# A change to a kernel

A Trainium2 kernel in raw Bass. Each change is traced through the code before it is run; then its result is given, and at the end why.

## The inputs

From the reference program:

~~~python
D_MODEL = 1024
BATCH = 1
SEQ = 512
DEPTH = 1
HEAD_DIM = 64
A_HEADS = 8
A_WIDTH = A_HEADS * HEAD_DIM
DECAY_LORA = 64
ICLR_LORA = 64
GATE_LORA = 160
GN_EPS = 64e-5
B_HEADS = 8
B_WIDTH = B_HEADS * HEAD_DIM
MOBA_BLOCK = 256
MOBA_TOP_K = 3
MOBA_Q_CHUNK = 16
FFN_HIDDEN = ((8 * D_MODEL // 3 + 255) // 256) * 256
RMS_EPS = 1e-6
SHIFT_WIDTH = 3 * A_WIDTH + DECAY_LORA + ICLR_LORA + GATE_LORA
PROJ_WIDTH = SHIFT_WIDTH + 3 * B_WIDTH + 2 * D_MODEL
kernel_name = "hybrid_rwkv7_moba_gated_block"
_drawn_inputs = setup_inputs
def setup_inputs(seed: int = 0) -> dict:
    key = jax.random.key(seed)
    ks = jax.random.split(key, 22)
    L = DEPTH
    f32 = jnp.float32
    def nrm(k, shape, scale):
        return jax.random.normal(k, shape, f32) * scale
    return {
        "x": nrm(ks[0], (BATCH, SEQ, D_MODEL), 1.0),
        "norm_mix_g": 1.0 + nrm(ks[1], (L, D_MODEL), 0.02),
        "w_in": nrm(ks[2], (L, D_MODEL, PROJ_WIDTH), D_MODEL ** -0.5),
        "mu_shift": jax.random.uniform(ks[3], (L, SHIFT_WIDTH), f32),
        "w0": jax.random.uniform(ks[4], (L, A_WIDTH), f32, -6.0, 0.0),
        "w_decay_up": nrm(ks[5], (L, DECAY_LORA, A_WIDTH), 0.5 * DECAY_LORA ** -0.5),
        "a0": nrm(ks[6], (L, A_WIDTH), 0.5),
        "w_iclr_up": nrm(ks[7], (L, ICLR_LORA, A_WIDTH), ICLR_LORA ** -0.5),
        "w_gate_up": nrm(ks[8], (L, GATE_LORA, A_WIDTH), GATE_LORA ** -0.5),
        "k_k": 0.85 + nrm(ks[9], (L, A_WIDTH), 0.05),
        "k_a": 1.0 + nrm(ks[10], (L, A_WIDTH), 0.05),
        "r_k": nrm(ks[11], (L, A_HEADS, HEAD_DIM), 0.1),
        "ln_x_w": 1.0 + nrm(ks[12], (L, A_WIDTH), 0.02),
        "ln_x_b": nrm(ks[13], (L, A_WIDTH), 0.02),
        "w_up_a": nrm(ks[14], (L, A_WIDTH, D_MODEL), A_WIDTH ** -0.5),
        "w_up_b": nrm(ks[15], (L, B_WIDTH, D_MODEL), B_WIDTH ** -0.5),
        "w_o": nrm(ks[16], (L, D_MODEL, D_MODEL), D_MODEL ** -0.5),
        "norm_ffn_g": 1.0 + nrm(ks[17], (L, D_MODEL), 0.02),
        "w_ffn_in": nrm(ks[18], (L, D_MODEL, 2 * FFN_HIDDEN), D_MODEL ** -0.5),
        "w_ffn_out": nrm(ks[19], (L, FFN_HIDDEN, D_MODEL), FFN_HIDDEN ** -0.5),
        "norm_final_g": 1.0 + nrm(ks[20], (D_MODEL,), 0.02),
    }
def setup_inputs(seed=0):
    import zlib
    import numpy as np
    out = dict(_drawn_inputs(seed))
    spreads = {}
    factors = {'norm_mix_g': 3.801,
     'w_decay_up': 7.212,
     'k_k': 27.079,
     'k_a': 3.041,
     'ln_x_w': 61.998,
     'ln_x_b': 59.278,
     'norm_ffn_g': 11.659,
     'norm_final_g': 8.763}
    for name, (base, spread) in spreads.items():
        noise = np.random.default_rng([zlib.crc32(name.encode()), seed]).standard_normal(out[name].shape)
        drawn = base * np.exp(spread * noise) if base else spread * noise
        out[name] = __import__('jax').numpy.asarray(drawn.astype(out[name].dtype))
    for name, factor in factors.items():
        out[name] = (out[name] * factor).astype(out[name].dtype)
    return out
~~~

## The kernel

This version passes the check below. Parts that the changes do not touch are left out, as marked.

~~~python
from contextlib import ExitStack
import concourse.bass as bass
from concourse import mybir
F32 = mybir.dt.float32
F32R = mybir.dt.float32r
U32 = mybir.dt.uint32
ALU = mybir.AluOpType
ACT = mybir.ActivationFunctionType
AX = mybir.AxisListType
P = 128
D = 1024
T = 512
KD = D // P
TT = T // P
HD = 64
# ... lines 16 to 18 left out
GL = 160
GH = GL // 2
F = 2816
FT = F // P
# ... lines 23 to 28 left out
C_WD, C_GD = 1536, 1664
C_Q = 1824
C_KB, C_VB = C_Q + 512, C_Q + 1024
C_GA = C_Q + 1536
C_GB = C_GA + D
U_LORA = 0
U_RKV = 3
U_QK = 15
U_VB = 23
U_GATE = 27
U_UP = 43
U_WO = 51
U_FI = 59
# ... lines 42 to 47 stand in the diff
NSPL = 2
PC = {}
_at = 0
for _n, _k in (("mu", 12), ("mu_wa", 1), ("mu_g", 2), ("w0", 4), ("a0", 4), ("k_k", 4), ("k_a", 4),
               ("r_k", 4), ("ln_w", 4), ("ln_b", 4), ("g_mix", 8), ("g_ffn", 8)):
    PC[_n] = (_at, _k)
    _at += _k
NPAR = _at
def build(nc, x, norm_mix_g, w_in, mu_shift, w0, w_decay_up, a0, w_iclr_up, w_gate_up, k_k, k_a, r_k,
          ln_x_w, ln_x_b, w_up_a, w_up_b, w_o, norm_ffn_g, w_ffn_in, w_ffn_out, norm_final_g, out):
    xd = x[0].rearrange("(t p) d -> p t d", p=P)
    outd = out[0].rearrange("(t p) d -> p t d", p=P)
    w_in, w_up_a, w_up_b, w_o = w_in[0], w_up_a[0], w_up_b[0], w_o[0]
    w_ffn_in, w_ffn_out = w_ffn_in[0], w_ffn_out[0]
    with ExitStack() as ctx:
        at = [(nc.sbuf_base + 31) // 32 * 32]
        top = [0]
        def sb(name, shape, dt=F32):
            t = nc.alloc_sbuf_tensor_at(name, shape, dt, offset=at[0])
            n = 4
            for s in shape[1:]:
                n *= s
            at[0] += (n + 31) // 32 * 32
            top[0] = max(top[0], at[0])
            assert at[0] <= nc.sbuf_usable_end, (name, at[0])
            return t
        def sem(name):
            return ctx.enter_context(nc.semaphore(name))
        PS = ctx.enter_context(nc.psum_tensor("PS", [P, 8, 512], F32))
        ident = sb("ident", [P, P])
        blk1 = sb("blk1", [P, P])
        par = sb("par", [P, NPAR])
        qk_dram = nc.dram_tensor("qk_scratch", (2 * NP_, P, T), F32).ap()
        omka = sb("omka", [P, 4])
        hT_hi = sb("hT_hi", [P, KD, T], F32R)
        hT_lo = sb("hT_lo", [P, KD, T], F32R)
        wraw = sb("wraw", [P, NRAW, 1024])
        w_hi = sb("w_hi", [P, NSPL, 1024], F32R)
# ... lines 86 to 91 stand in the diff
        mixers = at[0]
        at[0] = base
# ... lines 94 to 98 left out
        stage = sb("stage", [P, 2, NP_, T])
        at[0] = mixers
        xt = sb("xt", [P, TT, D])
        xn = sb("xn", [P, TT, D])
        junk = sb("junk", [P, D])
        prow = sb("prow", [P, P])
# ... lines 105 to 171 left out
        mixT_hi = sb("mixT_hi", [P, KD, T], F32R)
        mixT_lo = sb("mixT_lo", [P, KD, T], F32R)
        gmul = sb("gmul", [P, 2, 2, T])
        msum = sb("msum", [P, 2, T])
        at[0] = base
        act_hi = sb("act_hi", [P, FT, T], F32R)
        act_lo = sb("act_lo", [P, FT, T], F32R)
        x2 = sb("x2", [P, TT, D])
        at_gates = at[0]
        sgf = sb("sgf", [P, 2, T])
        gact = sb("gact", [P, 2, T])
        prod = sb("prod", [P, 2, T])
        at[0] = at_gates
        gates = sb("gates", [P, KD, 2, T])
# ... lines 186 to 203 stand in the diff
        par_T = sem("par_T")
        par_ready = sem("par_ready")
# ... lines 206 to 210 left out
        xn_ready = sem("xn_ready")
# ... lines 212 to 289 left out
        sgate_ready = sem("sgate_ready")
        gmul_ready = sem("gmul_ready")
# ... lines 292 to 297 stand in the diff
        gact_ready = sem("gact_ready")
        prod_ready = sem("prod_ready")
        acthi_ready = sem("acthi_ready")
        actlo_ready = sem("actlo_ready")
        zT_ready = sem("zT_ready")
        z_T = sem("z_T")
# ... lines 304 to 310 stand in the diff
        def wide(col, n=P):
            return col.unsqueeze(2).to_broadcast([P, col.shape[1], n])
# ... lines 313 to 316 left out
        def unit_width(u):
            return KD * GH if isinstance(u, int) and u in (U_LORA + 1, U_LORA + 2) else 1024
        def shift_bank(u):
# ... lines 320 to 325 stand in the diff
            def start_unit(u, fourth):
                slot = fourth % NRAW
                if not isinstance(u, int) or u >= NRAW:
                    sp.wait_ge(w_lo_ready, u - NRAW + 1)
                return slot
            def load_cols(u, fourth, w, c0, n=P, k0=0):
                slot = start_unit(u, fourth)
                dst = wraw[:, slot, 0:8 * n].rearrange("p (k c) -> p k c", k=8)
                src = w.rearrange("(k p) c -> p k c", p=P)
                for h in range(2):
                    sp.dma_start(dst[:, 4 * h:4 * h + 4, :], src[:, 4 * h:4 * h + 4, bass.ds(c0, n)])\
                      .then_inc(w_loaded[slot], 16)
            def load_rows(u, fourth, w, r0):
                slot = start_unit(u, fourth)
                for h in range(2):
                    sp.dma_start(wraw[:, slot, 512 * h:512 * h + 512],
# ... lines 342 to 347 stand in the diff
            load_cols(U_RKV, U_RKV, w_in, RKV_TILE[0] * P)
            sp.wait_ge(xT_ready, KD)
            sp.dma_start(wupda[0:HD, :], w_decay_up[0]).then_inc(lora_w_loaded, 16)
            sp.dma_start(wupda[HD:P, :], w_iclr_up[0]).then_inc(lora_w_loaded, 16)
            sp.dma_start(wupg[:], w_gate_up[0].rearrange("(h p) c -> p h c", p=GH)).then_inc(lora_w_loaded, 16)
            for j in range(1, 12):
                load_cols(U_RKV + j, U_RKV + j, w_in, RKV_TILE[j] * P)
            def store_qk(n):
                sp.wait_ge(fill_ready, n + 1)
                sp.dma_start(qk_dram[n].rearrange("p (a b) -> p a b", a=NP_), stage[:, n % 2, :, T - P:T])\
                  .then_inc(qk_stored[n % 2], 16)
            for n in range(2 * NP_):
                u = U_QK + n
                load_cols(u, u, w_in, (C_KB if n % 2 else C_Q) + P * (n // 2))
                if n >= 4:
                    store_qk(n - 4)
            for j in range(4):
                u = U_VB + j
                slot = start_unit(u, u)
                for h in range(2):
                    sp.dma_start(wraw[:, slot, 512 * h:512 * h + 512],
# ... lines 369 to 389 stand in the diff
                    dst = wraw[:, slot, :].rearrange("p (k c) -> p k c", k=8)
                    for h, w in enumerate((w_up_a, w_up_b)):
                        sp.dma_start(dst[:, 4 * h:4 * h + 4, :],
                                     w.rearrange("(k p) c -> p k c", p=P)[:, :, bass.ds((4 * i + m) * P, P)])\
                          .then_inc(w_loaded[slot], 16)
            for k in range(KD):
                load_rows(U_WO + k, U_WO + k, w_o, P * k)
            with sp.Fori(0, FT // 2) as i:
                for j in range(2):
                    u = U_FI + 4 * i + 2 * j
                    f = U_FI + 2 * j
                    load_cols(u, f, w_ffn_in, (2 * i + j) * P)
                    load_cols(u + 1, f + 1, w_ffn_in, F + (2 * i + j) * P)
            load_rows(U_FO, U_FO, w_ffn_out, 0)
            with sp.Fori(0, (FT - 2) // 4) as i:
# ... lines 405 to 417 stand in the diff
            def link(ins):
# ... lines 419 to 434 stand in the diff
            link(pool.memset(blk1[:], 0.0))
            pool.memset(blk1[0:HD, 0:HD], 1.0)
            link(pool.memset(blk1[HD:P, HD:P], 1.0))
            pool.memset(ss[:, 2, :], 0.0).then_inc(consts, 1)
            pool.memset(raw[:, :, 0:1], 0.0).then_inc(zeros_ready, 1)
            pool.wait_ge(xT_ready, KD)
            pool.wait_ge(par_ready, 1)
# ... lines 442 to 472 left out
            def keys(c):
# ... lines 474 to 478 left out
                link(pool.tensor_tensor(kk[:], kc, wide(pc("k_k")), ALU.mult))
                pool.tensor_tensor(sq[:], kk[:], kk[:], ALU.mult).then_inc(kkf_sq, 1)
            def factors(c):
# ... lines 482 to 485 left out
                link(pool.tensor_tensor(kp[:], aT[:], wide(pc("k_a")), ALU.mult))
# ... lines 487 to 499 left out
                pool.tensor_tensor(Kt[:], kp[:], En[:], ALU.mult).then_inc(B_K_ready, 1)
# ... lines 501 to 505 left out
                pool.tensor_tensor(kkE_R[:, par_, :, 1, :], r_c, Ep[:], ALU.mult).then_inc(kkE_R_ready, 1)
# ... lines 507 to 515 left out
                pool.tensor_tensor(rk[:], rk[:], wide(pc("r_k")), ALU.mult).then_inc(rk_ready, 1)
# ... lines 517 to 523 left out
            def after_y(c):
# ... lines 525 to 527 left out
                pool.tensor_tensor(ysq, yc[:], yc[:], ALU.mult).then_inc(ysq_ready, 1)
            def after_y2(c):
                pool.wait_ge(yrstd_ready, c + 1)
                pool.tensor_tensor(yT[:].rearrange("p i (two d) -> p two i d", two=2),
                                   yc[:].rearrange("p (two i) d -> p two i d", two=2),
                                   wide(yvar[:], HD).rearrange("p (two i) d -> p two i d", two=2),
                                   ALU.mult).then_inc(yn_ready, 1)
            def after_y3(c):
# ... lines 536 to 539 left out
                pool.tensor_tensor(yT[:], yT[:], gsb[:], ALU.mult).then_inc(ya_ready, 1)
# ... lines 541 to 561 left out
            pool.tensor_scalar(alibi[:, 0, :], dist[:], 0.5, None, ALU.mult).then_inc(alibi_ready, 1)
            pool.tensor_scalar(alibi[:, 1, :], dist[:], 0.25, None, ALU.mult).then_inc(alibi_ready, 1)
# ... lines 564 to 573 left out
        def _(act):
            def split_hi(u, fourth):
                s = fourth % NRAW
                act.wait_ge(w_loaded[s], (u - fourth % NRAW) // NRAW * 32 + 32 if isinstance(u, int)
                            else (u - s) * (32 // NRAW) + 32)
                if not isinstance(u, int) or u >= NSPL:
# ... lines 580 to 599 stand in the diff
                for k in range(KD):
                    act.wait_ge(xT_ready, which * KD + k + 1)
                    if which == 0 and k == 0:
                        act.wait_ge(par_ready, 1)
                    act.activation(hT_hi[:, k, :], PS[:, k, :], ACT.Copy, scale=pc(name, k, 1))\
                       .then_inc(hhi_ready, 1)
            h_hi(0, "g_mix")
            def raw_tile(u):
                act.wait_ge(w_used, u + 1)
                if u >= 2:
                    act.wait_ge(mixed_ready, u - 1)
                act.activation(raw[:, u % 2, 1:T + 1], PS[:, shift_bank(u), :], ACT.Copy).then_inc(raw_ready, 1)
            def lora_inputs():
# ... lines 613 to 615 left out
                act.activation(gdT[:], lmix[0:GH, 1:3, :], ACT.Sigmoid).then_inc(lora_ready, 1)
# ... lines 617 to 641 left out
            def norms(c):
                act.wait_ge(nrm2_ready, c + 1)
                act.activation(rinv[:], rinv[:], ACT.Sqrt).then_inc(nrm_ready, 1)
            def tokens(c):
                for i, (dst, bank) in enumerate(((V_tok, 2), (B_tok, 3), (K_tok, 0))):
# ... lines 647 to 650 left out
                    act.activation(dst[:], PS[:, bank, :], ACT.Copy).then_inc(tok_ready, 1)
# ... lines 652 to 677 left out
            def ystd(c):
                act.wait_ge(yvar_ready, c + 1)
                act.activation(yvar[:], yvar[:], ACT.Sqrt).then_inc(ystd_ready, 1)
# ... lines 681 to 705 left out
            def fill_out(n):
                act.wait_ge(w_used, U_QK + n + 1)
                if n >= 2:
                    act.wait_ge(qk_stored[n % 2], 16 * (n // 2))
                act.activation(stage[:, n % 2, :, T - P:T], cols(1, "p (a b) -> p a b", b=P), ACT.Copy,
# ... lines 711 to 719 stand in the diff
                merge(c, 0, 0)
                merge(c, 0, 1)
                if more:
# ... lines 723 to 725 left out
                if more:
# ... lines 727 to 733 left out
                if more:
                    exps(c + 1)
                for li in range(4, 6):
# ... lines 737 to 748 stand in the diff
            split_hi(U_VB + 3, U_VB + 3)
            ya_hi(TT - 1)
            for j in range(2, 4):
                split_hi(U_VB + j + 2, U_VB + j + 2)
            act.wait_ge(yalo_ready, TT)
            act.wait_ge(w_used, U_VB + 4)
            for t in range(TT):
                act.activation(V_b[:, t, :], PS[:, VB_BANK[t], :], ACT.Copy).then_inc(vb_ready, 1)
            def probs(h, t):
# ... lines 758 to 762 left out
                act.activation(Pr[:, k % 2, 0:n], sc[:, k % 2, 0:n], ACT.Exp, bias=nmax[:, h % 2, t:t + 1],
                               scale=-1.0, accum_out=rsum[:, h % 2, t:t + 1]).then_inc(Pr_ready, 1)
# ... lines 765 to 790 left out
            for k in range(KD):
                act.activation(gates[:, k], gates[:, k], ACT.Sigmoid).then_inc(sgate_ready, 1)
                split_hi(U_UP + k + 2, U_UP + k + 2)
                if k:
                    mix_hi(k - 1)
# ... lines 796 to 804 stand in the diff
                    u = U_FI + 4 * i + 2 * j
                    f = U_FI + 2 * j
                    split_hi(u + 2, f + 2)
                    act.wait_ge(w_used, u + 1)
                    act.activation(sgf[:, j, :], PS[:, 2 * j, :], ACT.Sigmoid).then_inc(sgf_ready, 1)
                    split_hi(u + 3, f + 3)
                    act.wait_ge(prod_ready, 2 * i + j + 3)
                    act.activation(act_hi[:, bass.ds(2 * i + j, 1), :], prod[:, j:j + 1, :], ACT.Copy)\
                       .then_inc(acthi_ready, 1)
# ... lines 814 to 822 stand in the diff
        @block.vector
        def _(dve):
# ... lines 825 to 829 left out
            def split_lo(u, fourth):
                s, q = fourth % NRAW, fourth % NSPL
                dve.wait_ge(w_hi_ready, u + 1)
                n = unit_width(u)
                dve.tensor_tensor(w_lo[:, q, 0:n], wraw[:, s, 0:n], w_hi[:, q, 0:n].bitcast(F32), ALU.subtract)\
                   .then_inc(w_lo_ready, 1)
            def mean_square(which, t):
                k = which * TT + t
# ... lines 838 to 865 stand in the diff
            def shift(u):
                np_, j = P, u % 2
                if u == U_LORA:
                    dst, mu = lmix[:, 0, :], pc("mu_wa")
                elif u < U_RKV:
                    np_ = GH
                    dst, mu = lmix[0:GH, u, :], par[0:GH, PC["mu_g"][0] + u - 1:PC["mu_g"][0] + u]
                else:
                    tile = RKV_TILE[u - U_RKV]
                    dst, mu = rkvT[:, tile, :], pc("mu", tile, 1)
# ... lines 876 to 879 left out
                dve.scalar_tensor_tensor(out=dst, in0=rawd[0:np_, j, :], scalar=mu, in1=raw[0:np_, j, 1:T + 1],
                                         op0=ALU.mult, op1=ALU.add).then_inc(mixed_ready, 1)
# ... lines 882 to 897 left out
            def scores(c):
                for q in range(10):
# ... lines 900 to 903 left out
                    if q < 2:
                        dst = M_ts[:, 4 * odd:4 * odd + 4, :]
                        mask = m_st[:].unsqueeze(1).to_broadcast([P, 4, P])
                        src = cols(q % 4, "p (h t) -> p h t", h=4)
                    else:
                        h = 4 * odd + 2 * ((q - 2) % 4 // 2)
                        dst = (MT_rb if q < 6 else LK_rk)[:, h:h + 2]
                        mask = m_si[:].unsqueeze(1).to_broadcast([P, 2, 2, P])
                        src = cols(q % 4, "p (h k t) -> p h k t", h=2, k=2)
                    dve.copy_predicated(out=dst, mask=mask.bitcast(U32), data=src).then_inc(score_ready, 1)
# ... lines 914 to 924 left out
            def merge(c, li, half):
# ... lines 926 to 928 left out
                if li < 5:
                    dve.tensor_tensor(PR[:, half], w, lmask[:, li + 1, :].unsqueeze(1).to_broadcast([P, 4, P]),
                                      ALU.mult).then_inc(pr_ready, 1)
# ... lines 932 to 939 left out
            def bonus(c):
# ... lines 941 to 943 left out
                dve.tensor_tensor(bonv[:], cols(2, "p (a b) -> p a b", b=P), rkvT[:, 8:12, c * P:(c + 1) * P],
                                  ALU.mult).then_inc(bonv_ready, 1)
            def state(c):
                src = PS[:, 0, 0:256].rearrange("p (a d) -> p a d", d=HD)
                dve.wait_ge(s_mm, c + 1)
                dve.wait_ge(gg_ready, c + 1)
                if c:
                    link(dve.tensor_tensor(S_tmp[:], src, S_sb[:], ALU.add))
                    dve.wait_ge(y_mm, c + 1)
                    dve.tensor_tensor(S_sb[:], S_tmp[:], wide(gg[:], HD), ALU.mult).then_inc(S_ready, 1)
                else:
                    dve.tensor_tensor(S_sb[:], src, wide(gg[:], HD), ALU.mult).then_inc(S_ready, 1)
            def y_centre(c):
# ... lines 957 to 962 left out
                dve.scalar_tensor_tensor(out=yc[:].rearrange("p (a b) d -> p a b d", a=2),
                                         in0=wide(ysum[:], HD).rearrange("p (a b) d -> p a b d", a=2),
                                         scalar=-1.0 / HD, in1=y.rearrange("p a (b d) -> p a b d", d=HD),
                                         op0=ALU.mult, op1=ALU.add).then_inc(yc_ready, 1)
            def y_var(c):
                dve.wait_ge(ysq_ready, c + 1)
                link(dve.tensor_reduce(yvar[:], ysq, AX.X, ALU.add))
                dve.tensor_scalar(yvar[:], yvar[:], 1.0 / HD, GN_EPS, ALU.mult, ALU.add).then_inc(yvar_ready, 1)
# ... lines 971 to 979 left out
            for u in range(N_SHIFT):
                split_lo(u + 2, u + 2)
# ... lines 982 to 987 left out
                if u == 10:
# ... lines 989 to 1001 stand in the diff
                    key_norm(c + 1)
# ... lines 1003 to 1005 left out
                if more:
# ... lines 1007 to 1010 left out
                    ya_lo(c - 1)
# ... lines 1012 to 1026 stand in the diff
            ya_lo(TT - 1)
            for j in range(2, 4):
                split_lo(U_VB + j + 2, U_VB + j + 2)
            def score_bias(h, t):
# ... lines 1031 to 1036 left out
                dve.tensor_tensor_reduce(sc[:, k % 2, 0:w], PS[:, 2 + k % 2, 0:w], alibi[:, h % 2, T - w:T],
                                         1.0, 3e38, ALU.add, ALU.min, nmax[:, h % 2, t:t + 1]).then_inc(sc_ready, 1)
            def attn_out(h):
# ... lines 1040 to 1045 left out
                dve.tensor_tensor(O_sb[:, :, HD * (h % 2):HD * (h % 2) + HD],
                                  PS[:, 6, 0:256].rearrange("p (t d) -> p t d", d=HD), wide(rrec[:, h % 2, :], HD),
                                  ALU.mult).then_inc(O_ready, 1)
# ... lines 1049 to 1055 left out
            for h in range(NH):
                p = h // 2
                for t in range(TT):
# ... lines 1059 to 1061 left out
                    if t % 2:
                        gate_half = TT * h + t
                        split_lo(U_GATE + gate_half // 2 + 2, U_GATE + gate_half // 2 + 2)
                        dve.wait_ge(w_used, U_GATE + gate_half // 2 + 1)
# ... lines 1066 to 1074 left out
            dve.memset(ss[:, 0, 0:1], 0.0).then_inc(gmul_ready, 2)
# ... lines 1076 to 1079 left out
            for k in range(KD):
                split_lo(U_UP + k + 2, U_UP + k + 2)
                dve.wait_ge(sgate_ready, k + 1)
                dve.wait_ge(w_used, U_UP + k + 1)
                dve.tensor_tensor(gmul[:, k % 2], gates[:, k], PS[:, 2 * (k % 2):2 * (k % 2) + 2, :], ALU.mult)\
# ... lines 1085 to 1087 left out
            mix_lo(KD - 1)
            for k in range(KD):
# ... lines 1090 to 1103 stand in the diff
                    u = U_FI + 4 * i + 2 * j
                    f = U_FI + 2 * j
                    k = 2 * i + j
                    split_lo(u + 2, f + 2)
                    dve.wait_ge(sgf_ready, k + 1)
                    dve.tensor_tensor(gact[:, j, :], sgf[:, j, :], PS[:, 2 * j, :], ALU.mult).then_inc(gact_ready, 1)
                    split_lo(u + 3, f + 3)
                    dve.wait_ge(gact_ready, k + 1)
                    dve.wait_ge(w_used, u + 2)
                    dve.tensor_tensor(prod[:, j, :], gact[:, j, :], PS[:, 2 * j + 1, :], ALU.mult)\
                       .then_inc(prod_ready, 1)
                    dve.wait_ge(acthi_ready, k + 1)
                    dve.tensor_tensor(act_lo[:, bass.ds(k, 1), :], prod[:, j:j + 1, :],
                                      act_hi[:, bass.ds(k, 1), :].bitcast(F32), ALU.subtract)\
                       .then_inc(actlo_ready, 1)
# ... lines 1119 to 1140 stand in the diff
                pe.matmul(out_, a_hi, b_hi, start=start, stop=False)
                pe.matmul(out_, a_hi, b_lo, start=False, stop=False)
                return pe.matmul(out_, a_lo, b_hi, start=False, stop=stop)
            def project(u, fourth, bank, width=P, act_=(hT_hi, hT_lo), k0=0, nk=KD, fresh=None):
                q = fourth % NSPL
                for k in range(nk):
                    if fresh is not None:
                        pe.wait_ge(hlo_ready, fresh + k + 1)
                    w = slice((k0 + k) * width, (k0 + k + 1) * width)
                    ins = three(PS[0:width, bank, :], w_hi[:, q, w], w_lo[:, q, w], act_[0][:, k, :],
                                act_[1][:, k, :], k == 0, k == nk - 1)
# ... lines 1152 to 1169 stand in the diff
                    pe.wait_ge(tok_ready, 3 * c)
                else:
# ... lines 1172 to 1213 left out
            def tokens(c):
                cs = slice(c * P, (c + 1) * P)
                for i, (bank, sd) in enumerate(((2, 7), (3, 8), (0, 9))):
                    pe.wait_ge(score_ready, 10 * c + sd)
                    for p in range(NP_):
                        src = (rkvT[:, 8 + p, cs], Bt[:, p, :], Kt[:, p, :])[i]
# ... lines 1220 to 1258 left out
            def fill(c, i, k0, nk):
# ... lines 1260 to 1269 left out
                if k == KD - 1:
                    ins.then_inc(w_used, 1)
# ... lines 1272 to 1342 left out
            for u in range(N_SHIFT):
# ... lines 1344 to 1346 left out
                project(u, u, shift_bank(u), GH if u in (U_LORA + 1, U_LORA + 2) else P, fresh=0 if u == 0 else None)\
                    .then_inc(w_used, 1)
# ... lines 1349 to 1355 left out
            for c in range(TT):
                more = c + 1 < TT
# ... lines 1358 to 1378 left out
            for j in range(4):
# ... lines 1380 to 1391 left out
                ins.then_inc(w_used, 1)
# ... lines 1393 to 1429 left out
            def gate(k):
                n = k // 2
                u = U_GATE + n
                q = u % NSPL
                if k % 2 == 0:
                    take(u)
                    if n >= 2:
                        pe.wait_ge(gates_stored, n - 1)
                    elif n:
                        pe.wait_ge(yT_ready, TT)
                    else:
                        pe.wait_ge(vb_ready, 1)
                for kt in range(4 * (k % 2), 4 * (k % 2) + 4):
                    w = slice(kt * P, (kt + 1) * P)
                    ins = three(PS[:, n % 2, :], w_hi[:, q, w], w_lo[:, q, w], hT_hi[:, kt, :], hT_lo[:, kt, :],
                                kt == 0, kt == KD - 1)
# ... lines 1446 to 1456 stand in the diff
                if k % 8 == 2 and k > 8:
                    out_T(k // 8 - 1)
# ... lines 1459 to 1463 left out
            with pe.Fori(0, KD // 4) as i:
                for m in range(4):
# ... lines 1466 to 1470 left out
                    project(u, U_UP + m, b + 1, act_=(obT_hi, obT_lo), k0=4, nk=4).then_inc(w_used, 1)
            def by_rows(u, fourth, k, start, stop):
# ... lines 1473 to 1479 stand in the diff
                    for h in range(2):
# ... lines 1481 to 1491 stand in the diff
                    for g in range(2):
                        u = U_FI + 4 * i + 2 * j + g
# ... lines 1494 to 1496 left out
                            pe.wait_ge(prod_ready, k + 1)
                        project(u, f, 2 * j + g, fresh=KD if j == g == 0 else None).then_inc(w_used, 1)
# ... lines 1499 to 1512 stand in the diff
            with pe.Fori(0, (FT - 2) // 4) as i:
                for j in range(4):
                    down(U_FO + 1 + 4 * i + j, U_FO + 1 + j, 4 * i + 1 + j, False, False)
            down(U_FO + FT - 1, U_FO + FT - 1, FT - 1, False, True)
            pe.wait_ge(zT_ready, KD)
            for t in range(TT):
                for m in range(KD):
                    ins = pe.transpose(PS[:, 2 * t + m // 4, (m % 4) * P:(m % 4 + 1) * P],
                                       zT[:, m, t * P:(t + 1) * P], ident[:])
                ins.then_inc(z_T, 1)
_INS = ["x", "norm_mix_g", "w_in", "mu_shift", "w0", "w_decay_up", "a0", "w_iclr_up", "w_gate_up", "k_k", "k_a",
# ... lines 1524 to 1539 left out
~~~

## The check

Each version is built for the chip and then run in the instruction-level simulator with its race detector on. The run must end, and the outputs must be finite and agree with the reference within bounds. A version can fail by a data race, a semaphore race, a deadlock, NaN or inf, wrong values, a read of memory that it has not written, or a refusal by the build. The simulator fills memory that was never written with NaN and refuses most reads of bytes that still belong to an earlier tile.

## Change 1, to the kernel above

~~~diff
--- before.py
+++ after.py
@@ -42,6 +42,8 @@
 U_FO = 103
 N_UNITS = U_FO + FT
 N_SHIFT = 15
+WO_ORDER = [2, 3, 0, 1]
+Z_ORDER = [4, 5, 6, 7, 0, 1, 2, 3]
 RKV_TILE = [4, 5, 6, 7, 0, 1, 2, 3, 8, 9, 10, 11]
 VB_BANK = [0, 5, 6, 7]
 NRAW = 4
@@ -86,6 +88,7 @@
         w_lo = sb("w_lo", [P, NSPL, 1024], F32R)
         ss = sb("ss", [P, 3, TT])
         rstd = sb("rstd", [P, 3, TT])
+        warm = sb("warm", [P, 4])
         base = at[0]
         yaT_hi = sb("yaT_hi", [P, NP_, T], F32R)
         yaT_lo = sb("yaT_lo", [P, NP_, T], F32R)
@@ -186,18 +189,20 @@
         at[0] = base
         xn2 = sb("xn2", [P, TT, D])
         junk2 = sb("junk2", [P, D])
+        gfin = sb("gfin", [P, D])
         at[0] = base
         zT = sb("zT", [P, KD, T])
         x3 = sb("x3", [P, TT, D])
-        gfin = sb("gfin", [P, D])
-        fin = sb("fin", [P, 2, D])
+        fin = sb("fin", [P, TT, D])
         junk3 = sb("junk3", [P, D])
         w_loaded = [sem(f"w_loaded{i}") for i in range(NRAW)]
         w_hi_ready = sem("w_hi_ready")
         w_lo_ready = sem("w_lo_ready")
         w_used = sem("w_used")
         prow_zero = sem("prow_zero")
-        par_loaded = sem("par_loaded")
+        warm_set = sem("warm_set")
+        par_loaded_pool = sem("par_loaded_pool")
+        par_loaded_sp = sem("par_loaded_sp")
         x_loaded = [sem(f"x_loaded{i}") for i in range(TT)]
         lora_w_loaded = sem("lora_w_loaded")
         consts = sem("consts")
@@ -292,6 +297,8 @@
         msum_ready = sem("msum_ready")
         mixhi_ready = sem("mixhi_ready")
         mixlo_ready = sem("mixlo_ready")
+        wo_mm = sem("wo_mm")
+        z_mm_out = sem("z_mm_out")
         x_again = sem("x_again")
         x2_ready = sem("x2_ready")
         sgf_ready = sem("sgf_ready")
@@ -304,7 +311,7 @@
         x3_ready = sem("x3_ready")
         gfin_loaded = sem("gfin_loaded")
         fin_ready = sem("fin_ready")
-        out_done = [sem(f"out_done{i}") for i in range(2)]
+        out_done = sem("out_done")
         def pc(name, i=0, n=None):
             o, k = PC[name]
             return par[:, o + i:o + i + (k if n is None else n)]
@@ -320,6 +327,15 @@
             return 4 + u % 2 if u else 0
         def cols(bank, shape, **k):
             return PS[:, bank, :].rearrange(shape, **k)
+        param_rows = ((mu_shift[0, 0:1536], "mu", P), (mu_shift[0, C_WD:C_WD + P], "mu_wa", P),
+                      (mu_shift[0, C_GD:C_GD + GL], "mu_g", GH), (w0[0], "w0", P), (a0[0], "a0", P),
+                      (k_k[0], "k_k", P), (k_a[0], "k_a", P), (r_k[0].rearrange("h d -> (h d)"), "r_k", P),
+                      (ln_x_w[0], "ln_w", P), (ln_x_b[0], "ln_b", P), (norm_mix_g[0], "g_mix", P),
+                      (norm_ffn_g[0], "g_ffn", P))
+        def load_param(queue, row, loaded):
+            src, name, wdt = row
+            o, k = PC[name]
+            queue.dma_start(prow[o:o + k, 0:wdt], src.rearrange("(r c) -> r c", c=wdt)).then_inc(loaded, 16)
         block = ctx.enter_context(nc.Block())
         @block.sync
         def _(sp):
@@ -342,6 +358,9 @@
                                  w[bass.ds(r0, P), 512 * h:512 * h + 512]).then_inc(w_loaded[slot], 16)
             for t in range(TT):
                 sp.dma_start(xt[:, t, :], xd[:, t, :]).then_inc(x_loaded[t], 16)
+            sp.wait_ge(prow_zero, 1)
+            for r in param_rows[1::2]:
+                load_param(sp, r, par_loaded_sp)
             load_cols(U_LORA, U_LORA, w_in, C_WD)
             for h in range(2):
                 load_cols(U_LORA + 1 + h, U_LORA + 1 + h, w_in, C_GD + GH * h, n=GH)
@@ -369,21 +388,23 @@
                                  w_in[(2 * j + h) * P:(2 * j + h + 1) * P, C_VB:C_VB + AW])\
                       .then_inc(w_loaded[slot], 16)
                 store_qk(4 + j)
+            def load_gates(k, fourth):
+                load_cols(U_GATE + 2 * k, fourth, w_in, C_GA + k * P)
+                load_cols(U_GATE + 2 * k + 1, fourth + 1, w_in, C_GB + k * P)
+            load_gates(0, U_GATE)
             sp.wait_ge(y_mm, TT)
             for i in range(2):
                 sp.wait_ge(qk_stored[i], 16 * NP_)
             for p in range(NP_):
                 sp.dma_start(qkT[:, 2 * p:2 * p + 2, :], qk_dram[2 * p:2 * p + 2].rearrange("n p t -> p n t"))\
                   .then_inc(qk_loaded[p], 16)
+            load_gates(1, U_GATE + 2)
+            with sp.Fori(1, KD // 2) as i:
+                for m in range(2):
+                    load_gates(2 * i + m, U_GATE + 2 * m)
             sp.wait_ge(yalo_ready, TT)
             for t in range(TT):
                 sp.dma_start(x2[:, t, :], xd[:, t, :]).then_inc(x_again, 16)
-            with sp.Fori(0, KD // 2) as i:
-                for m in range(2):
-                    u = U_GATE + 4 * i + 2 * m
-                    f = U_GATE + 2 * m
-                    load_cols(u, f, w_in, C_GA + (2 * i + m) * P)
-                    load_cols(u + 1, f + 1, w_in, C_GB + (2 * i + m) * P)
             with sp.Fori(0, KD // 4) as i:
                 for m in range(4):
                     slot = start_unit(U_UP + 4 * i + m, U_UP + m)
@@ -405,13 +426,12 @@
                 for j in range(4):
                     load_rows(U_FO + 1 + 4 * i + j, U_FO + 1 + j, w_ffn_out, (4 * i + 1 + j) * P)
             load_rows(U_FO + FT - 1, U_FO + FT - 1, w_ffn_out, (FT - 1) * P)
-            sp.wait_ge(w_used, N_UNITS)
+            sp.wait_ge(actlo_ready, FT)
             sp.dma_start(gfin[:], norm_final_g.partition_broadcast(P)).then_inc(gfin_loaded, 16)
             for t in range(TT):
                 sp.wait_ge(fin_ready, t + 1)
-                sp.dma_start(outd[:, t, :], fin[:, t % 2, :]).then_inc(out_done[t % 2], 16)
-            for i in range(2):
-                sp.wait_ge(out_done[i], 16 * TT // 2)
+                sp.dma_start(outd[:, t, :], fin[:, t, :]).then_inc(out_done, 16)
+            sp.wait_ge(out_done, 16 * TT)
         @block.gpsimd
         def _(pool):
             n = [0]
@@ -419,16 +439,11 @@
                 n[0] += 1
                 ins.then_inc(pool_order, 1)
                 pool.wait_ge(pool_order, n[0])
+            pool.memset(warm[:], 1.0).then_inc(warm_set, 1)
             pool.memset(prow[:], 0.0).then_inc(prow_zero, 1)
             pool.wait_ge(prow_zero, 1)
-            rows = ((mu_shift[0, 0:1536], "mu", P), (mu_shift[0, C_WD:C_WD + P], "mu_wa", P),
-                    (mu_shift[0, C_GD:C_GD + GL], "mu_g", GH), (w0[0], "w0", P), (a0[0], "a0", P),
-                    (k_k[0], "k_k", P), (k_a[0], "k_a", P), (r_k[0].rearrange("h d -> (h d)"), "r_k", P),
-                    (ln_x_w[0], "ln_w", P), (ln_x_b[0], "ln_b", P), (norm_mix_g[0], "g_mix", P),
-                    (norm_ffn_g[0], "g_ffn", P))
-            for src, name, wdt in rows:
-                o, k = PC[name]
-                pool.dma_start(prow[o:o + k, 0:wdt], src.rearrange("(r c) -> r c", c=wdt)).then_inc(par_loaded, 16)
+            for r in param_rows[0::2]:
+                load_param(pool, r, par_loaded_pool)
             link(pool.memset(tmpi[:], 1.0))
             link(pool.affine_select(out=ident[:], in_=tmpi[:], compare_op=ALU.is_equal, fill=0.0, base=0,
                                     pattern=[[-1, P]], channel_multiplier=1))
@@ -580,20 +595,24 @@
                     act.wait_ge(w_used, u - NSPL + 1)
                 n = unit_width(u)
                 act.activation(w_hi[:, fourth % NSPL, 0:n], wraw[:, s, 0:n], ACT.Copy).then_inc(w_hi_ready, 1)
-            def squares(src, junk_, which, t, ready):
+            def squares(src, junk_, which, t, ready, tile=None):
+                tile = t if tile is None else tile
                 act.wait_ge(*ready)
                 if which or t:
                     act.wait_ge(ss_ready, which * TT + t)
-                act.activation(junk_[:], src[:, t, :], ACT.Square, accum_out=ss[:, which, t:t + 1])\
+                act.activation(junk_[:], src[:, tile, :], ACT.Square, accum_out=ss[:, which, t:t + 1])\
                    .then_inc(ss_ready, 1)
             def std(k):
                 act.wait_ge(ms_ready, k + 1)
                 act.activation(rstd[:, k // TT, k % TT:k % TT + 1], ss[:, k // TT, k % TT:k % TT + 1], ACT.Sqrt)\
                    .then_inc(std_ready, 1)
+            act.wait_ge(warm_set, 1)
+            act.activation(warm[:, 1:2], warm[:, 0:1], ACT.Sqrt)
             for t in range(TT):
                 squares(xt, junk, 0, t, (x_loaded[t], 16))
-            for t in range(TT):
-                std(t)
+                if t:
+                    std(t - 1)
+            std(TT - 1)
             split_hi(0, 0)
             split_hi(1, 1)
             def h_hi(which, name):
@@ -711,9 +730,6 @@
                                scale=1.0 if n % 2 else -HD ** -0.5).then_inc(fill_ready, 1)
             for c in range(TT):
                 more = c + 1 < TT
-                if c:
-                    split_hi(U_QK + 2 * c, U_QK + 2 * c)
-                    split_hi(U_QK + 2 * c + 1, U_QK + 2 * c + 1)
                 tokens(c)
                 if c:
                     y_affine(c - 1)
@@ -737,12 +753,11 @@
                     merge(c, li, 0)
                     merge(c, li, 1)
                 fill_out(2 * c)
+                split_hi(U_QK + 2 * c + 2, U_QK + 2 * c + 2)
                 gate_out(c)
                 minus_u(c)
                 fill_out(2 * c + 1)
-                if not more:
-                    split_hi(U_VB, U_VB)
-                    split_hi(U_VB + 1, U_VB + 1)
+                split_hi(U_QK + 2 * c + 3, U_QK + 2 * c + 3)
                 ystd(c)
             split_hi(U_VB + 2, U_VB + 2)
             y_affine(TT - 1)
@@ -796,9 +811,10 @@
             mix_hi(KD - 1)
             for k in range(KD):
                 split_hi(U_WO + k + 2, U_WO + k + 2)
-            for t in range(TT):
-                squares(x2, junk2, 1, t, (x2_ready, t + 1))
-                std(TT + t)
+            act.activation(warm[:, 2:3], warm[:, 0:1], ACT.Sqrt)
+            for n, t in enumerate(WO_ORDER):
+                squares(x2, junk2, 1, n, (x2_ready, n + 1), t)
+                std(TT + n)
             h_hi(1, "g_ffn")
             with act.Fori(0, FT // 2) as i:
                 for j in range(2):
@@ -814,9 +830,11 @@
             with act.Fori(0, (FT - 2) // 4) as i:
                 for j in range(4):
                     split_hi(U_FO + 2 + 4 * i + j, U_FO + 2 + j)
-            act.wait_ge(w_used, N_UNITS)
-            for m in range(1, KD, 2):
+            for n in range(1, KD, 2):
+                m = Z_ORDER[n]
+                act.wait_ge(z_mm_out, n + 1)
                 act.activation(zT[:, m, :], PS[:, m, :], ACT.Copy).then_inc(zT_ready, 1)
+            act.activation(warm[:, 3:4], warm[:, 0:1], ACT.Sqrt)
             for t in range(TT):
                 squares(x3, junk3, 2, t, (x3_ready, t + 1))
                 std(2 * TT + t)
@@ -838,28 +856,30 @@
                 dve.wait_ge(ss_ready, k + 1)
                 s = ss[:, which, t:t + 1]
                 dve.tensor_scalar(s, s, 1.0 / D, RMS_EPS, ALU.mult, ALU.add).then_inc(ms_ready, 1)
-            def norm(src, dst, which, t):
+            def norm(src, dst, which, t, tile=None):
+                tile = t if tile is None else tile
                 k = which * TT + t
                 dve.wait_ge(std_ready, k + 1)
                 r = rstd[:, which, t:t + 1]
                 dve.reciprocal(r, r).then_inc(rstd_ready, 1)
                 dve.wait_ge(rstd_ready, k + 1)
                 if dst is not None:
-                    dve.tensor_scalar(dst[:, t, :], src[:, t, :], r, None, ALU.mult).then_inc(xn_ready, 1)
+                    dve.tensor_scalar(dst[:, tile, :], src[:, tile, :], r, None, ALU.mult).then_inc(xn_ready, 1)
             def h_lo(which, name):
                 for k in range(KD):
                     dve.wait_ge(hhi_ready, which * KD + k + 1)
                     dve.scalar_tensor_tensor(out=hT_lo[:, k, :], in0=PS[:, k, :], scalar=pc(name, k, 1),
                                              in1=hT_hi[:, k, :].bitcast(F32), op0=ALU.mult, op1=ALU.subtract)\
                        .then_inc(hlo_ready, 1)
+            for t in range(TT):
+                mean_square(0, t)
+                if t:
+                    norm(xt, xn, 0, t - 1)
+            norm(xt, xn, 0, TT - 1)
             dve.wait_ge(par_T, 1)
-            dve.tensor_copy(par[:], PS[:, 7, 0:NPAR]).then_inc(par_ready, 1)
+            dve.tensor_copy(par[:], PS[:, 7, T - P:T - P + NPAR]).then_inc(par_ready, 1)
             dve.wait_ge(par_ready, 1)
             dve.tensor_scalar(omka[:], pc("k_a"), -1.0, 1.0, ALU.mult, ALU.add).then_inc(omka_ready, 1)
-            for t in range(TT):
-                mean_square(0, t)
-            for t in range(TT):
-                norm(xt, xn, 0, t)
             split_lo(0, 0)
             split_lo(1, 1)
             h_lo(0, "g_mix")
@@ -989,13 +1009,12 @@
                     key_norm2(0)
             for c in range(TT):
                 more = c + 1 < TT
-                if c:
-                    split_lo(U_QK + 2 * c, U_QK + 2 * c)
-                    split_lo(U_QK + 2 * c + 1, U_QK + 2 * c + 1)
                 scores(c)
                 first_merge(c)
                 merge(c, 0, 0)
                 merge(c, 0, 1)
+                if c:
+                    split_lo(U_QK + 2 * c + 1, U_QK + 2 * c + 1)
                 merge(c, 1, 0)
                 merge(c, 1, 1)
                 if more:
@@ -1012,15 +1031,15 @@
                 for li in range(4, 6):
                     merge(c, li, 0)
                     merge(c, li, 1)
+                split_lo(U_QK + 2 * c + 2, U_QK + 2 * c + 2)
                 state_g(c)
                 bonus(c)
                 if more:
                     state(c)
+                else:
+                    split_lo(U_VB + 1, U_VB + 1)
                 y_centre(c)
                 y_var(c)
-                if not more:
-                    split_lo(U_VB, U_VB)
-                    split_lo(U_VB + 1, U_VB + 1)
                 y_rstd(c)
             split_lo(U_VB + 2, U_VB + 2)
             split_lo(U_VB + 3, U_VB + 3)
@@ -1090,14 +1109,19 @@
                 split_lo(U_WO + k + 2, U_WO + k + 2)
             dve.memset(ss[:, 0, 0:1], 0.0).then_inc(prod_ready, 2)
             dve.wait_ge(x_again, 16 * TT)
-            dve.wait_ge(w_used, U_WO + KD)
-            for t in range(TT):
+            for n, t in enumerate(WO_ORDER):
+                if n < TT - 1:
+                    dve.wait_ge(wo_mm, n + 1)
+                else:
+                    dve.wait_ge(w_used, U_WO + KD)
                 dve.tensor_tensor(x2[:, t, :].rearrange("p (a b) -> p a b", a=2),
                                   x2[:, t, :].rearrange("p (a b) -> p a b", a=2), PS[:, 2 * t:2 * t + 2, :],
                                   ALU.add).then_inc(x2_ready, 1)
-            for t in range(TT):
-                mean_square(1, t)
-                norm(x2, xn2, 1, t)
+                if n:
+                    mean_square(1, n - 1)
+                    norm(x2, xn2, 1, n - 1, WO_ORDER[n - 1])
+            mean_square(1, TT - 1)
+            norm(x2, xn2, 1, TT - 1, WO_ORDER[TT - 1])
             h_lo(1, "g_ffn")
             with dve.Fori(0, FT // 2) as i:
                 for j in range(2):
@@ -1119,22 +1143,25 @@
             with dve.Fori(0, (FT - 2) // 4) as i:
                 for j in range(4):
                     split_lo(U_FO + 2 + 4 * i + j, U_FO + 2 + j)
-            dve.wait_ge(w_used, N_UNITS)
-            for m in range(0, KD, 2):
+            for n in range(0, KD, 2):
+                m = Z_ORDER[n]
+                dve.wait_ge(z_mm_out, n + 1)
                 dve.tensor_copy(zT[:, m, :], PS[:, m, :]).then_inc(zT_ready, 1)
+            def finish(t):
+                mean_square(2, t)
+                norm(None, None, 2, t)
+                if t == 0:
+                    dve.wait_ge(gfin_loaded, 16)
+                dve.scalar_tensor_tensor(out=fin[:, t, :], in0=x3[:, t, :], scalar=rstd[:, 2, t:t + 1],
+                                         in1=gfin[:], op0=ALU.mult, op1=ALU.mult).then_inc(fin_ready, 1)
             for t in range(TT):
                 dve.wait_ge(z_T, t + 1)
                 dve.tensor_tensor(x3[:, t, :].rearrange("p (a b) -> p a b", a=2),
                                   x2[:, t, :].rearrange("p (a b) -> p a b", a=2), PS[:, 2 * t:2 * t + 2, :],
                                   ALU.add).then_inc(x3_ready, 1)
-                mean_square(2, t)
-            dve.wait_ge(gfin_loaded, 16)
-            for t in range(TT):
-                norm(None, None, 2, t)
-                if t >= 2:
-                    dve.wait_ge(out_done[t % 2], 16 * (t // 2))
-                dve.scalar_tensor_tensor(out=fin[:, t % 2, :], in0=x3[:, t, :], scalar=rstd[:, 2, t:t + 1],
-                                         in1=gfin[:], op0=ALU.mult, op1=ALU.mult).then_inc(fin_ready, 1)
+                if t:
+                    finish(t - 1)
+            finish(TT - 1)
         @block.tensor
         def _(pe):
             def three(out_, a_hi, a_lo, b_hi, b_lo, start, stop):
@@ -1152,18 +1179,21 @@
                 return ins
             def take(u):
                 pe.wait_ge(w_lo_ready, u + 1)
-            def transposes(which, src):
-                for t in range(TT):
-                    pe.wait_ge(xn_ready, which * TT + t + 1)
+            def transposes(which, src, order):
+                for n, t in enumerate(order):
+                    pe.wait_ge(xn_ready, which * TT + n + 1)
+                    if which == 0 and n == TT - 1:
+                        pe.wait_ge(par_loaded_pool, 16 * len(param_rows[0::2]))
+                        pe.wait_ge(par_loaded_sp, 16 * len(param_rows[1::2]))
+                        pe.transpose(PS[:, 7, T - P:T - P + NPAR], prow[0:NPAR, :], ident[0:NPAR, 0:NPAR])\
+                          .then_inc(par_T, 1)
+                        pe.wait_ge(par_ready, 1)
                     for k in range(KD):
                         ins = pe.transpose(PS[:, k, t * P:(t + 1) * P], src[:, t, k * P:(k + 1) * P], ident[:])
-                        if t == TT - 1:
+                        if n == TT - 1:
                             ins.then_inc(xT_ready, 1)
             pe.wait_ge(consts, 1)
-            pe.wait_ge(par_loaded, 16 * 12)
-            pe.transpose(PS[:, 7, 0:NPAR], prow[0:NPAR, :], ident[0:NPAR, 0:NPAR]).then_inc(par_T, 1)
-            pe.wait_ge(par_ready, 1)
-            transposes(0, xn)
+            transposes(0, xn, range(TT))
             def lora(c):
                 cs = slice(c * P, (c + 1) * P)
                 if c:
@@ -1446,11 +1476,12 @@
                 if k % 2:
                     ins.then_inc(w_used, 1)
             NK = TT * NH
+            gate(0)
             attn_scores(0)
             for k in range(NK):
                 if k + 1 < NK:
                     attn_scores(k + 1)
-                gate(k)
+                    gate(k + 1)
                 probs_T(k)
                 if k:
                     values(k - 1)
@@ -1473,7 +1504,7 @@
                 q = fourth % NSPL
                 take(u)
                 pe.wait_ge(mixlo_ready, k + 1)
-                for t in (2, 3, 0, 1):
+                for n, t in enumerate(WO_ORDER):
                     if k == 0 and t == 0:
                         pe.wait_ge(gmul_ready, KD + 2)
                     ts = slice(t * P, (t + 1) * P)
@@ -1481,11 +1512,13 @@
                         w = slice(512 * h, 512 * h + 512)
                         ins = three(PS[:, 2 * t + h, :], mixT_hi[:, k, ts], mixT_lo[:, k, ts], w_hi[:, q, w],
                                     w_lo[:, q, w], start, stop)
+                    if stop and n < TT - 1:
+                        ins.then_inc(wo_mm, 1)
                 ins.then_inc(w_used, 1)
             for k in range(KD):
                 by_rows(U_WO + k, U_WO + k, k, k == 0, k == KD - 1)
             pe.wait_ge(x2_ready, TT)
-            transposes(1, xn2)
+            transposes(1, xn2, WO_ORDER)
             with pe.Fori(0, FT // 2) as i:
                 for j in range(2):
                     k = 2 * i + j
@@ -1499,14 +1532,17 @@
             def down(u, fourth, k, start, stop):
                 q = fourth % NSPL
                 take(u)
-                for m in (4, 5, 6, 7, 0, 1, 2, 3):
+                for m in Z_ORDER:
                     if start and m == 0:
                         pe.wait_ge(prod_ready, FT + 2)
                     w = slice(m * P, (m + 1) * P)
                     rows = (act_hi[:, k, :], act_lo[:, k, :]) if isinstance(k, int) else \
                         tuple(a[:, bass.ds(k, 1), :].rearrange("p a b -> p (a b)") for a in (act_hi, act_lo))
                     ins = three(PS[:, m, :], w_hi[:, q, w], w_lo[:, q, w], rows[0], rows[1], start, stop)
-                ins.then_inc(w_used, 1)
+                    if stop:
+                        ins.then_inc(z_mm_out, 1)
+                if not stop:
+                    ins.then_inc(w_used, 1)
             pe.wait_ge(actlo_ready, 1)
             down(U_FO, U_FO, 0, True, False)
             pe.wait_ge(actlo_ready, FT)
~~~

### Trace

1. The hunks in order:
- Constants: `WO_ORDER = [2,3,0,1]` and `Z_ORDER`.
- SBUF: `warm` [P,4] before `base`; `gfin` moves behind `junk2`; `fin` grows to [P,TT,D].
- Semaphores: `warm_set`, `par_loaded_pool`, `par_loaded_sp`, `wo_mm`, `z_mm_out`; `out_done` becomes a single one.
- SP: half of the parameter rows; gate units are loaded earlier, `x2` later; `gfin` is loaded after `actlo_ready` FT.
- Pool: memset of `warm`, six parameter rows.
- ACT: `squares` takes a tile; `std` is interleaved; QK/VB splits move; `zT` waits on `z_mm_out`.
- DVE: norms come before `par`; splits move; `x2` goes in `WO_ORDER`; `finish` is interleaved.
- PE: the parameter transpose goes to bank 7, columns 384 on; `gate` runs one half earlier; `wo_mm` and `z_mm_out` are added; the last `down` drops `w_used`.

2. Parameters. NPAR = 12+1+2+7*4+16 = 59, so the target is columns 384..442 of bank 7. PE waits for 96 on each of the two semaphores, six DMAs each, with a separate semaphore per queue. SP's DMAs follow `sp.wait_ge(prow_zero, 1)`. Can DVE starve PE? DVE issues all four norms (`xn_ready` = 4) before `wait_ge(par_T, 1)`, and from DVE PE needs only `xn_ready` 4. PE then waits for `par_ready` before tile 3 overwrites those columns, so DVE's read of bank 7 is alone. Closed by that wait.

3. First norm. ACT: squares 0, squares 1, std(0) needing `ms_ready` 1, squares 2, and so on. DVE: mean_square 0, mean_square 1 (`ss_ready` 2), norm 0 (`std_ready` 1). Squares 1 needs only `ss_ready` 1, so no cycle forms; the last trip is std(3) on `ms_ready` 4, which mean_square 3 gives.

4. `warm`. Pool writes all four columns, ACT waits for `warm_set`, then reads column 0 and writes columns 1, 2 and 3. Nothing else touches them. Growth is 32 bytes.

5. QK splits. The shift phase splits up to unit 16. ACT then does 17, 18 at c=0, 19, 20 at c=1, 21, 22 at c=2, and 23, 24 at c=3. DVE does 17 at c=0, 18 and 19 at c=1, 20 and 21 at c=2, 22, 23 and 24 at c=3. The sequence is unbroken, so `w_hi_ready` and `w_lo_ready` keep their meaning. `split_hi(17)` waits for `w_used` 16, as `fill_out(0)` already does. PE's placement of `fill` is left out, so a cycle through it cannot be excluded from the print, nor is one shown.

6. Gate loads. Units 27 and 28 wait for `w_lo_ready` 24 and 25, reached in chunk 3, with no need of `qkT`. Units 29 and 30 wait for 26 and 27. The Fori begins at u = 31 with fourth 27: both slot 3. The last, unit 42, waits for `w_lo_ready` 39, reached in attention. `x2` follows, and DVE waits for `x_again` 64. That order runs through.

7. Gates on PE. `gate(0)` takes unit 27, split before attention, and waits for `vb_ready` 1, which frees bank 0. At k=3 `gate(4)` takes 29 and waits for `gates_stored` 1; DVE splits 29 at its step 1 and needs `w_used` 28, given by `gate(1)` in PE's k=0. At k=30 comes `gate(31)`, the last. Counts match.

8. WO. For k=7, tiles 2, 3, 0 raise `wo_mm` to 1, 2, 3, and tile 1 raises `w_used`. DVE reads banks 4,5 then 6,7 then 0,1 while PE is in others. Could `junk2` or `xn2`, now written while PE still reads `mixT`, overlap it? `mixT`'s offset hangs on left-out lines, so this stays open. `transposes(1, ...)` waits for x2_ready 4, then `xn_ready` 4+n+1, and norm n writes tile `WO_ORDER[n]`: consistent.

9. Down projection. Who waits for the dropped `w_used`? The printed waits on N_UNITS are all removed. `z_mm_out` n+1 names bank `Z_ORDER[n]`; DVE takes 4,6,0,2 and ACT 5,7,1,3. `zT` covers act_hi rows 0..7, while PE's last unit reads row 21. PE's matmuls complete in program order, as the Trainium skill's TensorE page states, so the earlier rows are finished.

10. `gfin`'s bytes. `xn2` is 4*1024*4 = 16384 and `junk2` 4096, so `gfin` is at base+20480..24575. `act_hi` has 2048 bytes per row, so this is rows 10 and 11. Does the DMA hit them while PE reads? The last `load_rows` (u = U_FO+21) waited for `w_lo_ready` U_FO+18. That implies `split_hi(U_FO+17)`, which waited for `w_used` U_FO+16, so `down` 0..15 is complete. The early load is ordered behind the readers of rows 10 and 11.

11. What later uses those bytes? `at[0] = base`, `zT` is 8*512*4 = 16384, then `x3` at base+16384..32767. `x3[:, 1, :]` starts at 16384+4096 = 20480 and ends at 24575: exactly `gfin`. Previously `gfin` stood after `x3`.

12. DVE's tail by hand. t=0: wait `z_T` 1, write x3 tile 0. t=1: wait `z_T` 2, write x3 tile 1, which is `gfin`'s memory; only then `finish(0)`, with `dve.wait_ge(gfin_loaded, 16)`. Is the write ordered with the DMA in another way? `z_T` comes from PE, which waited for `zT_ready`; none of PE, ACT or DVE has waited for `gfin_loaded`. SP waits for `fin_ready`, which comes later. So the DMA write of `gfin` and the DVE write of `x3[:, 1, :]` are unordered. ACT's `squares` of tile 1 reads the same bytes, also with no wait for `gfin_loaded`.

13. Suppose the DMA lands early. Then `finish(0)` multiplies by `in1=gfin[:]`, which now holds x3 tile 1, and all four output tiles are wrong. So the overlap does harm on every timing.

14. `fin` at base+32768..49151 and `junk3` up to 53247 lie below `x2` (base+90112). `out_done` 64 counts four DMAs, and each `fin` tile is written once. Nothing else there.

15. Weighing: the clash of `gfin` with `x3[:, 1, :]` is certain from printed sizes. With the race detector on, the unordered DMA and DVE writes should be reported before the overwritten gains are read. A refused read of `gfin` is the second possibility, if the detector took the writes as ordered. The forecast is a data race on `gfin` / `x3` tile 1.

Verdict before the run: it fails with a data race (chance of passing: 3 in 100).

### Result

The version failed with a data race.

~~~text
RaceCondition: Single-core race (core 0)
WRITE(x3_146) without proper synchronization with prior op WRITE(gfin_144) that updates gfin_loaded to 16, but this WRITE only waited on gfin_loaded >= 0. The prior op is SDMA packets on HWDGE queue of SP (qSPDynamicHW) engines 0,1,2,3,4,5,6,7,8,9,10,11,12,13,14,15 (#279 on engine 0).
Prior Instruction I-579 :  SP DMACopy wait:S[actlo_ready]>=22 out=[dt.float32@gfin_144_set:[[1024, 128], [1, 1024]]] in=[dt.float32@in_norm_final_g_dram_set:[[0, 128], [1, 1024]]] queue=qSPDynamicHW mode=Copy oob_is_err=True cce_op=AluOpType.bypass single_packet=False ant_dge_precooked=True  update:S[gfin_loaded]+=16
Current Instruction I-2997 : DVE TensorTensor wait:S[z_T]>=2 out=[dt.float32@x3_146_set+1024:[[4096, 128], [1, 1024]]] in=[dt.float32@x2_137_set+1024:[[4096, 128], [1, 1024]], dt.float32@PS_set+1024:[[4096, 128], [1, 1024]]] op=AluOpType.add  update:S[x3_ready]++1
~~~

## Trying a fix

Steps 11 and 12 found this fault. The prior write is I-579, SP's load of `gfin_144` after `actlo_ready` >= 22; the current one is I-2997, DVE's add into `x3_146_set+1024`, tile 1, which waited for `z_T` >= 2 and only `gfin_loaded` >= 0. `gfin` needs bytes clear of the tail tiles.

~~~diff
--- before.py
+++ after.py
@@ -190,7 +190,7 @@
         xn2 = sb("xn2", [P, TT, D])
         junk2 = sb("junk2", [P, D])
-        gfin = sb("gfin", [P, D])
         at[0] = base
         zT = sb("zT", [P, KD, T])
+        gfin = sb("gfin", [P, D])
         x3 = sb("x3", [P, TT, D])
         fin = sb("fin", [P, TT, D])
~~~

`gfin` now takes base+16384..20479, `act_hi` rows 8 and 9, whose readers finished before SP's last weight load. `x3` follows to 36863, `fin` to 53247 and `junk3` to 57343, all below `x2` at 90112. The shifted tiles are written after `z_T`, when every `down` is complete. The failing run got as far as this tail, so earlier overlaps such as `mixT` against `junk2` are unlikely to remain; a later hidden fault is the main risk. Chance of passing: 93 in 100.

The patched version passed the check.

The run confirms that, with `gfin` between `zT` and `x3`, no race is reported and the outputs agree; the patched version was not run on a chip. The patch cures the fault, because the bytes are no longer shared. It adds no wait and gives up no part of the change: the early load and the four `fin` tiles stay. Behind `junk3`, over `act_lo` rows 4 and 5, would also serve.

## Why change 1 failed

The load and DVE's write of `x3` tile 1 shared bytes with no wait between them. The rule that only the full completion count shows a DMA's data landed is the Trainium skill's, on its DMA page. Before the change `gfin` was allocated directly after `x3`, which kept their bytes apart.

A chip would be harmed too (not run): if the DMA lands first, the gains are overwritten before `finish(0)` reads them; if it lands after the write, token tile 1 is replaced by the gains.

The trace in hindsight. The forecast before the run of change 1 was right. Steps 10 to 12 decided it and hold. Step 13 works out only the early landing, but its conclusion that harm is done also holds for the late one, where tile 1 is lost. Step 5 left PE's `fill` open and step 8 left the place of `mixT` open, both resting on left-out lines. The patched version keeps both of these parts, so under the checker neither fails; the printed lines alone do not prove either of them.

To carry over. When a buffer moves between overlays that restart at the same base, add up its bytes against every buffer of the phase in which it is still read. The first other write to any shared byte must be ordered after the load's completion and also after the last read of the loaded data. Here a wait for `gfin_loaded` ahead of the write of `x3` tile 1 would order the two writes, but the gains would still be overwritten before `finish(0)` reads them.
